# Fused layer: RWKV and HGRN head scans between normalised projections

A Trainium2 kernel in Tile, and a series of changes to it. Each change is traced through the code, then its result is given.

For each half of the sequence the kernel runs one projection `gemm` per block of at most 128 columns (the very first block in `start`) on TensorE, with high/low float32r pairs. Every `kk` of a `gemm` calls `self.step()`, which advances each lane of `self.scans` by one `yield`, so evacuations, `rwkv_front`, `rwkv_scan`, `rwkv_norm` and `hgrn_scan` are interleaved with the matmuls at counted steps. A block's evacuation runs in `flush` at `kk == 0` of the next block and queues the later work. Most tiles of the "scan" pool have one slot per tag, column tiles share `AB` slots of tag "a", and the PSUM tags have two or three; under `manual_schedule` the emitted order decides who gets a slot next. Results of both head types go to DRAM, are read back by `refill`, and pass the output projection, residual and final norm.

## The inputs

The reference program's inputs, by name, type and shape:

~~~text
x: float32 [1, 1024, 2048]
norm_g: float32 [1, 2048]
w_in: float32 [1, 2048, 8384]
mu: float32 [1, 4288]
w0: float32 [1, 1024]
w2: float32 [1, 96, 1024]
a0: float32 [1, 1024]
a2: float32 [1, 96, 1024]
k_k: float32 [1, 1024]
k_a: float32 [1, 1024]
r_k: float32 [1, 16, 64]
lnx_w: float32 [1, 1024]
lnx_b: float32 [1, 1024]
hgrn_norm_g: float32 [1, 1024]
lb_param: float32 [2, 1024]
w_out: float32 [1, 2048, 2048]
final_g: float32 [2048]
~~~

## The kernel

This version passes the check below. Parts that the changes do not touch are left out, as marked.

~~~python
import math
from functools import partial
from contextlib import ExitStack
import numpy as np
import concourse.bass as bass
import concourse.tile as tile
from concourse import mybir
F32 = mybir.dt.float32
F32R = mybir.dt.float32r
U8 = mybir.dt.uint8
AF = mybir.ActivationFunctionType
ALU = mybir.AluOpType
AX = mybir.AxisListType
P = 128
T = 1024
D = 2048
W = 1024
HT = 512
NK = D // P
NP = 8
LORA = 96
C0 = math.exp(-0.5)
NORM_EPS = 1e-6
LNX_EPS = 64e-5
# ... lines 25 to 30 left out
CID, CPK, CBO, CRS, CIQ, NCST = 0, 128, 384, 512, 1024, 1280
LEVELS = (1, 2, 4, 8, 16, 32)
def shape_constants():
# ... lines 34 to 47 left out
    u = np.arange(64)
    for l, b in enumerate(LEVELS):
        lo = 2 * b * (u // b)
        m[:, P + 64 * l : P + 64 * (l + 1)] = (p[:, None] >= lo) & (p[:, None] < lo + b)
    return c, m
class Layer:
    def __init__(self, ctx, tc):
        self.tc, self.nc = tc, tc.nc
        self.cp = ctx.enter_context(tc.tile_pool(name="const", bufs=1))
        self.ps = ctx.enter_context(tc.tile_pool(name="ps", bufs=1, space=bass.MemoryType.PSUM))
        self.dr = ctx.enter_context(tc.tile_pool(name="dr", bufs=1, space=bass.MemoryType.DRAM))
    def constants(self, cst, msk, vecs, ng):
        nc, cp = self.nc, self.cp
        self.cst = cp.tile([P, CIQ], F32, name="cst")
        self.csrc = cst
        self.msk = cp.tile([P, P + 64 * len(LEVELS)], U8, name="msk")
        self.vec = cp.tile([P, NVEC], F32, name="vec")
        nc.sync.dma_start(out=self.vec, in_=vecs)
        nc.sync.dma_start(out=self.cst[:, CID : CID + P], in_=cst[:, CID : CID + P])
        self.msrc = msk
        self.ident = self.cst[:, CID : CID + P]
        self.ng = cp.tile([P, NK], F32, name="ng")
        nc.sync.dma_start(out=self.ng, in_=ng)
    def derived(self):
        nc, cp, v = self.nc, self.cp, self.vec
        self.omu = cp.tile([P, 34], F32, name="omu")
        nc.vector.tensor_scalar(self.omu[:, 0:32], v[:, VMU : VMU + 32], -1.0, 1.0, op0=ALU.mult, op1=ALU.add)
        nc.vector.tensor_scalar(self.omu[:, 32:34], v[:, VMWD : VMWD + 2], -1.0, 1.0, op0=ALU.mult, op1=ALU.add)
        self.hw0 = cp.tile([P, NP], F32, name="hw0")
        self.ha0 = cp.tile([P, NP], F32, name="ha0")
        self.hka = cp.tile([P, NP], F32, name="hka")
        self.oka = cp.tile([P, NP], F32, name="oka")
        self.hhn = cp.tile([P, NP], F32, name="hhn")
# ... lines 81 to 84 left out
        mx = cp.tile([P, NP], F32, name="lbmx")
        e = cp.tile([P, 2, NP], F32, name="lbe")
# ... lines 87 to 92 left out
        lb = cp.tile([P, NP], F32, name="lb")
        nc.vector.tensor_tensor(lb, e[:, 0, :], mx, op=ALU.mult)
        self.fm = cp.tile([P, NP], F32, name="fm")
        self.fc = cp.tile([P, NP], F32, name="fc")
        nc.vector.tensor_scalar(self.fm, lb, -0.5, 0.5, op0=ALU.mult, op1=ALU.add)
        nc.vector.tensor_tensor(self.fc, lb, self.fm, op=ALU.add)
    def scan_state(self, ctx):
        nc = self.nc
        self.sp = ctx.enter_context(self.tc.tile_pool(name="scan", bufs=1))
        sp = self.sp
        mf = sp.tile([P, P + 64 * len(LEVELS)], F32, name="mf", tag="BK")
        nc.sync.dma_start(out=mf, in_=self.msrc)
        nc.gpsimd.tensor_copy(self.msk, mf)
        self.rstate = [self.dr.tile([P, 64], F32, name=f"rstate{i}") for i in range(NP)]
        self.hstate = [self.dr.tile([P, P], F32, name=f"hstate{i}") for i in range(NP)]
        self.ones = sp.tile([P, P], F32R, name="ones")
        nc.vector.tensor_copy(self.ones, self.cst[:, CBO : CBO + P])
        self.carry = sp.tile([P, 34], F32, name="carry")
        self.AT = sp.tile([P, 4, P], F32, name="AT")
        self.Ep = sp.tile([P, 8, 65], F32, name="Ep")
        self.YG = None
        self.TT = sp.tile([P, 8, P], F32, name="TT")
        self.LH = sp.tile([P, 8, 2, P], F32, name="LH")
        PX = sp.tile([P, 8, 64], F32, name="PX")
# ... lines 117 to 120 left out
    def psum(self, tag, bufs):
        return self.ps.tile([P, 512], F32, name=tag, tag=tag, bufs=bufs)
    def pg(self):
        return self.psum("g", 2)
    def pm(self):
        return self.psum("m", 3)
    def pc(self):
        return self.psum("c", 3)
    def tmp(self, name, bufs=1, n=HT, parts=P, tag=None):
        return self.sp.tile([parts, n], F32, name=name, tag=tag or name, bufs=bufs)
    def col_tile(self, name):
        return self.ap.tile([P, HT + 1], F32, name=name, tag="a", bufs=AB)
    def halves(self, name, src, tags=(None, None)):
        shape = list(src.shape)
        return tuple(self.sp.tile(shape, F32R, name=name + n, tag=t or name + n) for n, t in zip("hl", tags))
    def product(self, ps, w, x):
        pairs = [(a, b) for a, b in ((0, 0), (0, 1), (1, 0)) if a < len(w)]
        for n, (a, b) in enumerate(pairs):
            self.nc.tensor.matmul(ps, lhsT=w[a], rhs=x[b], start=n == 0, stop=n == len(pairs) - 1)
    def shifted(self, dst, ps, col, mu, half, rows=P):
        nc = self.nc
        s = self.col_tile("shift")
        if half == 0:
            nc.gpsimd.memset(s[:rows, 0:1], 0.0)
        else:
            nc.gpsimd.tensor_copy(s[:rows, 0:1], self.carry[:rows, col : col + 1])
        nc.scalar.activation(s[:rows, 1:], ps[:rows, :], AF.Copy, scale=mu[:rows])
# ... lines 148 to 151 left out
        if half == 0:
            nc.gpsimd.tensor_copy(self.carry[:rows, col : col + 1], s[:rows, HT : HT + 1])
    def rwkv_evac(self, which, i, half, ps, t):
        nc = self.nc
        mu = self.vec[:, VMU + 8 * which + i : VMU + 8 * which + i + 1]
        yield from self.shifted(t, ps, 8 * which + i, mu, half)
        if which == 3:
            yield
            th = self.tmp("th", 2)
            nc.scalar.activation(th, t, AF.Tanh, scale=0.5)
            yield
            nc.vector.scalar_tensor_tensor(t, th, 1.0, t, op0=ALU.add, op1=ALU.mult)
    def lora_evac(self, which, half, ps, t, parts):
        yield from self.shifted(t, ps, 32 + which, self.vec[:, VMWD + which : VMWD + which + 1], half, LORA)
        yield
        if which == 0:
            self.nc.scalar.activation(t, t, AF.Tanh)
        yield from self.halving(*parts, t)
    def halving(self, hi, lo, src):
        self.nc.scalar.copy(hi, src)
        yield
        self.nc.vector.tensor_tensor(lo, src, hi.bitcast(F32), op=ALU.subtract)
    def later(self, steps, lane):
        yield from range(steps)
        yield from lane
    def hgrn_evac(self, which, i, ps, t):
        nc = self.nc
        if which == 0:
            f, k = t
            th = self.tmp("th", 2)
# ... lines 182 to 186 left out
            nc.vector.tensor_scalar(k, f, -1.0, 1.0, op0=ALU.mult, op1=ALU.add)
        elif which == 1:
            nc.scalar.copy(t[:, :, :, 0:64], ps.rearrange("p (c x t) -> p c x t", c=4, x=2))
        elif which == 2:
            nc.scalar.copy(t, ps)
        else:
            th = self.tmp("th", 2)
            nc.scalar.activation(th, ps, AF.Tanh, scale=0.5)
# ... lines 195 to 197 left out
    def hgrn_scan(self, i, half, f, k, q, v, g, y):
# ... lines 199 to 212 left out
        AT = self.AT
# ... lines 214 to 233 left out
        for l in range(1, 8):
# ... lines 235 to 246 left out
            nt = self.sp.tile([P, n], F32, name=f"tot{b}")
# ... lines 248 to 253 left out
            for c in range(nch):
                for x in (0, 1) if b < 64 else (0,):
                    nc.tensor.matmul(
                        pl[hp[x], c * 64 : (c + 1) * 64],
# ... lines 258 to 262 left out
            if b < 64:
# ... lines 264 to 268 left out
                )
            else:
                nc.scalar.copy(AT[0:64, :, 64:P], pl[0:64, 0:256].rearrange("p (c j) -> p c j", c=nch))
            yield from range(H03)
# ... lines 273 to 281 left out
        st = self.sp.tile([P, 5, P], F32, name="hst")
        states = [st[:, c, :] for c in range(5)]
        if half == 0:
            nc.gpsimd.memset(states[0], 0.0)
        else:
            nc.sync.dma_start(out=states[0], in_=self.hstate[i])
        for c in range(nch):
            nc.vector.scalar_tensor_tensor(
                states[c + 1], states[c], tot[:, c : c + 1], psu[:, cs[c]], op0=ALU.mult, op1=ALU.add
            )
        yield from range(H05)
        po = self.pm()
        for c in range(nch):
            nc.tensor.matmul(po[:, cs[c]], lhsT=AT[:, c, :], rhs=vt[:, cs[c]], start=True, stop=False)
            nc.tensor.matmul(po[:, cs[c]], lhsT=qp[:, cs[c]], rhs=states[c], start=False, stop=True)
        if half == 0:
            self.nc.sync.dma_start(out=self.hstate[i], in_=states[4])
        ss = self.tmp("hss", 1, 8)
        sq = self.tmp("th", 2)
        for c in range(nch):
# ... lines 302 to 315 left out
    def rwkv_front(self, i, k, thwd, adm, wh, got):
        nc, sp, cst = self.nc, self.sp, self.cst
        one = lambda tile_, off=0: tile_[:, off + i : off + i + 1]
        ch = lambda x: x.rearrange("p (c t) -> p c t", t=64)
        hp = (slice(0, 64), slice(64, P))
        kk = self.tmp("kk", tag="kk")
        nc.scalar.activation(kk, k, AF.Copy, scale=one(self.vec, VKK))
        ksq = self.tmp("ksq")
        nc.scalar.activation(ksq, kk, AF.Square)
        yield from range(F00)
        pz = self.pm()
        self.product(pz, [w[:, 0, :] for w in wh], thwd)
        thw = self.tmp("th", 2)
        nc.scalar.activation(thw, pz, AF.Tanh, scale=0.5, bias=one(self.hw0))
        pn = self.pm()
        for j in range(4):
            nc.tensor.matmul(
                pn[:, 2 * j : 2 * j + 2], lhsT=ksq[:, P * j : P * j + P], rhs=cst[:, CBO : CBO + P : 64],
                start=True, stop=True,
            )
        yield from range(F01)
        nc.vector.tensor_scalar_add(thw, thw, 1.0)
        if self.YG is None:
            self.YG = sp.tile([P, 2, HT], F32, name="Y", tag="L")
        G = self.YG[:, 1, :]
        nc.vector.tensor_tensor_scan(G, cst[:, CRS : CRS + HT], thw, initial=0.0, op0=ALU.mult, op1=ALU.add)
        yield from range(F02)
        pz = self.pm()
        self.product(pz, [w[:, 1, :] for w in wh], adm)
        tha = self.tmp("tha", tag="ksq")
        nc.scalar.activation(tha, pz, AF.Tanh, scale=0.5, bias=one(self.ha0))
        D2 = self.tmp("D2", 2, 8)
        for h in (0, 1):
            for e in (0, 1):
                nc.vector.tensor_scalar(D2[hp[h], e:8:2], pn[hp[e], h:8:2], 1e-24, -2.0, op0=ALU.max, op1=ALU.mult)
        nc.vector.reciprocal(D2, D2)
        yield from range(F03)
        Em = self.tmp("Em")
        nc.scalar.activation(Em, G, AF.Exp, scale=0.5 * C0)
        km = self.tmp("km")
        nc.scalar.activation(km, tha, AF.Identity, scale=one(self.hka), bias=one(self.oka))
        yield from range(F04)
        nc.vector.tensor_tensor(km, km, k, op=ALU.mult)
        yield from range(F05)
        ab = k
        nc.vector.scalar_tensor_tensor(ab, tha, 1.0, kk, op0=ALU.add, op1=ALU.mult)
        yield from range(F05)
        BK = sp.tile([P, 8, P], F32, name="BK")
        for x, flip in ((ab, 0), (km, 1)):
            for h in (0, 1):
                nc.vector.tensor_tensor(BK[hp[h], :, hp[h ^ flip]], ch(x)[hp[h]], ch(Em)[hp[h]], op=ALU.mult)
                yield from range(F06)
        got["front"] = kk, km, G, D2, BK
    def rwkv_scan(self, i, half, r, v, g, got, lsc, xsc, y):
        nc, sp, ident, cst = self.nc, self.sp, self.ident, self.cst
        Ep, TT, LH = self.Ep, self.TT, self.LH
        one = lambda tile_, off=0: tile_[:, off + i : off + i + 1]
        ch = lambda x: x.rearrange("p (c t) -> p c t", t=64)
        hp = (slice(0, 64), slice(64, P))
        X = sp.tile([P, 9, P], F32, name="Xs")
        for h in (0, 1):
            if half == 0:
                nc.gpsimd.memset(X[hp[h], 0, hp[h]], 0.0)
            else:
                nc.sync.dma_start(out=X[hp[h], 0, hp[h]], in_=self.rstate[i][hp[h], :])
        for h in (0, 1):
            nc.gpsimd.memset(LH[hp[1 - h], :, 0, hp[h]], 0.0)
        while "front" not in got:
            yield
        kk, km, G, D2, BK = got.pop("front")
        nc.scalar.activation(Ep[:, :, 1:65], ch(G), AF.Exp, scale=-0.5 * C0)
        yield from range(R00)
# ... lines 388 to 392 left out
        PA = sp.tile([P, 8, 64], F32, name="PA", tag="PA")
        PR = sp.tile([P, 8, P], F32, name="PR", tag="PR")
        yield from range(R08)
        for q in range(4):
            pp = self.pm()
# ... lines 398 to 417 left out
        for b in (0, 1):
            for h in (0, 1):
                nc.sync.dma_start(
                    out=lsc[b, :, h].rearrange("c s t -> s c t"),
                    in_=PA[64 * h + 32 * b : 64 * h + 32 * b + 32, :, 32 * b : 32 * b + 32],
                )
        L = sp.tile([P, 32, 32], F32, name="L", tag="L")
        nc.sync.dma_start(
            out=L.rearrange("p s t -> p (s t)"),
            in_=lsc.rearrange("b c h s t -> (b c h) (s t)").unsqueeze(0).broadcast_to([4, 32, 1024]),
        )
        Xi = sp.tile([P, 8, 32], F32, name="X")
# ... lines 430 to 449 left out
        self.product(pb, [self.ones], rh)
        bv = self.tmp("bv", tag="PA")
        nc.vector.tensor_tensor(bv, pb, v, op=ALU.mult)
        nc.scalar.activation(bv, bv, AF.Identity, bias=one(self.vec, VLB))
        yield from range(R12)
        BKt = sp.tile([P, 8, P], F32, name="BKt")
# ... lines 456 to 465 left out
        w = sp.tile([P, 16, 32], F32, name="Xw")
# ... lines 467 to 472 left out
        for k in range(15, -1, -1):
            n = 32 - 2 * k
            w = sp.tile([P, 8, 2, 32], F32, name="Xw")
# ... lines 476 to 479 left out
            nc.vector.tensor_reduce(Xi[:, :, 2 * k : 2 * k + 2].unsqueeze(3), w[:, :, :, 0:n], axis=AX.X, op=ALU.add)
            yield from range(1 if k >= 8 else 2)
        nc.sync.dma_start(
            out=xsc.rearrange("b c h (q s) t -> q (b c h) (s t)", q=4), in_=Xi.rearrange("p s t -> p (s t)")
        )
        Xc = sp.tile([P, 8, 32], F32, name="Xc", tag="X")
        for b in (0, 1):
            nc.sync.dma_start(out=Xc[64 * b : 64 * b + 64], in_=xsc[b].rearrange("c h s t -> (h s) c t"))
        yield from range(R14)
        Xt = Xc[0:64]
        Xr = sp.tile([P, 8, 32], F32, name="Xr", tag="Xw")
# ... lines 491 to 493 left out
        for b in (0, 1):
            for h in (0, 1):
                to = 64 * h + 32 * b
                (nc.gpsimd.tensor_copy if b == h else nc.scalar.copy)(
                    TT[to : to + 32, :, to : to + 32], Xr[64 * b + 32 * h : 64 * b + 32 * h + 32]
                )
# ... lines 500 to 505 left out
        Y1 = sp.tile([P, 8, 32], F32, name="Y1", tag="X")[64:P]
# ... lines 507 to 515 left out
                TT[64 * h : 64 * h + 32, :, 64 * h + 32 : 64 * h + 64],
                p2[0:32, :].rearrange("p (c h t) -> p c h t", h=2, t=32)[:, :, h],
            )
        yield from range(R17)
        self.YG = sp.tile([P, 2, HT], F32, name="Y", tag="L")
        Y = self.YG[:, 0, :].rearrange("p (j n) -> p j n", j=4)
        for c in range(8):
            j, e = c // 2, c % 2
            wc = Ep[:, c, 64:65]
            ps, py = self.pc(), self.pc()[:, 0:P]
            nc.tensor.matmul(ps[:, 0:P], lhsT=LH[:, c, 0, :], rhs=X[:, c, :], start=True, stop=True)
            nc.tensor.matmul(py, lhsT=LH[:, c, 1, :], rhs=X[:, c, :], start=True, stop=False)
            R = sp.tile([P, P], F32, name="R")
            nc.scalar.copy(R, ps[:, 0:P])
            SW = sp.tile([P, 64], F32, name="SW")
            for h in (0, 1):
                nc.gpsimd.tensor_scalar_mul(SW[hp[h], :], X[hp[h], c, hp[h]], wc[hp[h]])
            yield from range(R18)
            pu = ps[:, P : 2 * P]
# ... lines 535 to 543 left out
                        X[hp[h], c + 1, hp[h]], pq[hp[h], hp[h]], wc[hp[h]], SW[hp[h], :], op0=ALU.mult, op1=ALU.add
                    )
            nc.tensor.matmul(py, lhsT=PR[:, c, :], rhs=X[:, c, :], start=False, stop=True)
            for h in (0, 1):
                nc.scalar.copy(Y[hp[e], j, hp[h]], py[hp[h], hp[h]])
            yield from range(R20)
        if half == 0:
            for h in (0, 1):
                nc.sync.dma_start(out=self.rstate[i][hp[h], :], in_=X[hp[h], 8, hp[h]])
        self.queue("norm", self.rwkv_norm(i, Y, bv, g, y))
    def rwkv_norm(self, i, Y, bv, g, y):
        nc, ident = self.nc, self.ident
        one = lambda tile_, off=0: tile_[:, off + i : off + i + 1]
        Yg = Y.rearrange("p j (h n) -> p (j h) n", h=2)
        st = self.sp.tile([P, 3, 8], F32, name="gn")
        nc.vector.tensor_reduce(st[:, 0, :].unsqueeze(2), Yg, axis=AX.X, op=ALU.add)
        nc.gpsimd.tensor_scalar_mul(st[:, 0, :], st[:, 0, :], 1.0 / 64)
        yield from range(N00)
        nc.vector.tensor_tensor(Yg, Yg, st[:, 0, :].unsqueeze(2).broadcast_to([P, 8, 64]), op=ALU.subtract)
        sq = self.tmp("th", 2)
        nc.scalar.activation(sq.rearrange("p (j n) -> p j n", j=4), Y, AF.Square)
        yield from range(N01)
        nc.vector.tensor_reduce(st[:, 1, :].unsqueeze(2), sq.rearrange("p (g n) -> p g n", n=64), axis=AX.X, op=ALU.add)
        nc.gpsimd.tensor_scalar(st[:, 1, :], st[:, 1, :], 1.0 / 64, LNX_EPS, op0=ALU.mult, op1=ALU.add)
        nc.gpsimd.tensor_tensor(st[:, 2, :], st[:, 1, :], self.mhalf, op=ALU.pow)
        yield from range(N02)
        nc.vector.tensor_tensor(Yg, Yg, st[:, 2, :].unsqueeze(2).broadcast_to([P, 8, 64]), op=ALU.mult)
        yield from range(N03)
        pt = self.pm()
        for j in range(4):
            nc.tensor.transpose(pt[:, j * P : (j + 1) * P], Y[:, j, :], ident)
        yt = self.tmp("yr", tag="PR")
        nc.vector.scalar_tensor_tensor(yt, pt, one(self.vec, VLW), bv, op0=ALU.mult, op1=ALU.add)
        nc.vector.scalar_tensor_tensor(yt, yt, 0.5, g, op0=ALU.mult, op1=ALU.mult)
        self.nc.sync.dma_start(out=y, in_=yt)
    def split(self, hi, lo, src, high=None, low=None):
        (high or self.nc.scalar.copy)(hi, src)
        (low or self.nc.vector).tensor_tensor(lo, src, hi.bitcast(F32), op=ALU.subtract)
    def weights(self, blocks):
        self.plan, self.part = [], 0
        self.raws, self.parts, self.lows = [], [], []
        for w, col, n in blocks:
            ks = PART // max(n, P)
            self.plan += [(w, col, n, k, ks) for k in range(0, NK, ks)]
    def load(self, upto):
        nc, wp, plan = self.nc, self.wp, self.plan
        while len(self.raws) * 2 < min(upto, len(plan)):
            w, col, n, k, ks = plan[len(self.raws) * 2]
            raw = wp.tile([P, 2 * ks, PART // ks], F32, name="raw", bufs=RAWB)
            nc.sync.dma_start(
                out=raw[:, :, 0:n],
                in_=w[k * P : (k + 2 * ks) * P, col : col + n].rearrange("(k p) c -> p k c", p=P),
            )
            self.raws.append(raw)
    def halve(self, upto, pool=False):
        nc, wp, plan = self.nc, self.wp, self.plan
        while len(self.parts) < min(upto, len(plan)):
# ... lines 601 to 604 left out
            else:
                hi = wp.tile([P, ks, PART // ks], F32R, name="whi", bufs=WB)
                lo = wp.tile([P, ks, PART // ks], F32R, name="wlo", bufs=WB)
            raw = self.raws[m // 2][:, m % 2 * ks : (m % 2 + 1) * ks, 0:n]
            nc.scalar.copy(hi[:, :, 0:n], raw)
            self.lows.append(partial(
                (nc.gpsimd if pool else nc.vector).tensor_tensor,
                lo[:, :, 0:n], raw, hi[:, :, 0:n].bitcast(F32), op=ALU.subtract,
            ))
            self.parts.append((hi, lo))
    def lower(self):
        for low in self.lows:
            low()
        self.lows = []
    def feed(self):
        self.load(self.part + DAHEAD)
        self.halve(self.part + SAHEAD)
        self.part += 1
        return self.parts[self.part - 1]
    def gemm(self, xs, evac, refill=None, last=False):
# ... lines 625 to 627 left out
        for kk in range(NK):
# ... lines 629 to 637 left out
            if kk == 0:
                self.flush()
            if refill and (kk if last else kk >= NK - YL):
                next(refill)
            self.step()
# ... lines 643 to 646 left out
    def tile_product(self, ps, x, a, hi, lo, first, last):
        mm, ts = self.nc.tensor.matmul, slice(a * P, (a + 1) * P)
        mm(ps, lhsT=x[:, 0, ts], rhs=hi, start=first, stop=False)
        mm(ps, lhsT=x[:, 0, ts], rhs=lo, start=False, stop=False)
        mm(ps, lhsT=x[:, 1, ts], rhs=hi, start=False, stop=last)
    def out_gemm(self, xs, half, refill=None, last=False):
        _, col, n, _, ks = self.plan[self.part]
        self.odd = not self.odd
        ps = [t()[:, 0:n] for t in ((self.pg, self.pg, self.pc, self.pc) if self.odd else (self.pm, self.pm, self.pm, self.pc))]
        for kk in range(NK):
            if kk % ks == 0:
                hi, lo = self.feed()
            for a in range(4):
# ... lines 660 to 664 left out
                self.step()
            if refill and (kk if last else kk >= NK - YL):
                next(refill)
        if last and refill:
            next(refill)
        self.evac = lambda: self.queue("out", self.out_cols(half, col, ps))
    def out_last(self, xs, half, out):
        _, col, n, _, ks = self.plan[self.part]
# ... lines 673 to 678 left out
                self.tile_product(ps, xs[kk], a, self.kept[0][:, kk, :], self.kept[1][:, kk, :], kk == 0, kk == NK - 1)
                if kk == 0 and a == 0:
                    self.flush()
                self.step()
            self.out_add(half, a, col, ps)
            self.out_square(half, a, col, n)
            for _ in self.out_store(out, half, a, col):
                pass
    def step(self):
        for lane in list(self.scans):
            todo = self.scans[lane]
            if next(todo[0], self) is self:
                todo.pop(0)
                if not todo:
                    del self.scans[lane]
    def queue(self, lane, scan):
        where = self.held if self.hold and lane == "out" else self.scans
        where.setdefault(lane, []).append(scan)
    def drain(self, lane):
        for scan in self.scans.pop(lane, []):
            for _ in scan:
                pass
    def release(self):
        for lane, todo in self.held.items():
            self.scans.setdefault(lane, []).extend(todo)
        self.held = {}
    def flush(self):
        if self.evac:
            self.evac()
        self.evac = None
    def rstd(self, ss, n, count):
        nc = self.nc
        nc.gpsimd.tensor_scalar(ss, ss, 1.0 / count, NORM_EPS, op0=ALU.mult, op1=ALU.add)
        nc.gpsimd.tensor_tensor(ss, ss, self.mhalf[:, 0:n], op=ALU.pow)
    def start(self, xp, x, constants, xs):
# ... lines 714 to 716 left out
        ss = self.cp.tile([P, 4, 2], F32, name="xss")
        rs = self.cp.tile([P, 4], F32, name="xrs")
        xr = xp.tile([P, 4, D], F32, name="xr")
        sq = xp.tile([P, 2, D // 2], F32, name="sq")
# ... lines 721 to 728 left out
        def square(a):
            xa, xb = (xr[:, a, c] for c in halves)
            nc.scalar.activation(sq[:, 0, :], xa, AF.Square, accum_out=ss[:, a, 0:1])
            nc.vector.scalar_tensor_tensor(
                sq[:, 1, :], xb, 1.0, xb, op0=ALU.mult, op1=ALU.mult, accum_out=ss[:, a, 1:2]
            )
            nc.gpsimd.tensor_tensor(rs[:, a : a + 1], ss[:, a, 0:1], ss[:, a, 1:2], op=ALU.add)
            self.rstd(rs[:, a : a + 1], 1, D)
        def scale(g, e):
            for a in (2 * g, 2 * g + 1):
                xa, r = xr[:, a, (halves[0], slice(1024, 1536), slice(1536, D))[e]], rs[:, a : a + 1]
                if e == 1:
                    nc.scalar.activation(xa, xa, AF.Copy, scale=r)
                else:
                    (nc.gpsimd if e else nc.vector).tensor_scalar_mul(xa, xa, r)
        self.mhalf = self.cp.tile([P, 8], F32, name="mhalf")
        nc.gpsimd.memset(self.mhalf, -0.5)
        z = xp.tile([P, HT], mybir.dt.bfloat16, name="z")
# ... lines 747 to 754 left out
        for t in range(2 * NK + PREP):
            if t < 2 * NK:
# ... lines 757 to 761 left out
                if t in SQUARE:
                    square(2 + SQUARE.index(t))
                for n, u in enumerate(SCALE):
                    if t == u:
                        scale(*divmod(n, 3))
                if g == 0:
                    xs.append(self.xp.tile([P, 2, HT], F32R, name="xs", tag="xs", bufs=NK))
# ... lines 769 to 787 left out
    def prep_ahead(self, x, ng, half, dst):
        nc = self.nc
        xv = x[half * HT : (half + 1) * HT, :].rearrange("(a p) d -> p a d", p=P)
        ss = self.cp.tile([P, 4, 4], F32, name="xsa")
        for a in range(4):
            for b in range(4):
                xr = self.col_tile("xr")[:, 0:HT]
                nc.sync.dma_start(out=xr, in_=xv[:, a, b * HT : (b + 1) * HT])
                yield from range(A00)
                nc.scalar.activation(xr, xr, AF.Square, accum_out=ss[:, b, a : a + 1])
                yield from range(A01)
        rs = self.cp.tile([P, 4], F32, name="xra")
        nc.vector.tensor_reduce(rs.unsqueeze(2), ss.rearrange("p b a -> p a b"), axis=AX.X, op=ALU.add)
        self.rstd(rs, 4, D)
        for k in range(NK):
            xr = self.col_tile("xr")[:, 0:HT].rearrange("p (a d) -> p a d", a=4)
            nc.sync.dma_start(out=xr, in_=xv[:, :, k * P : (k + 1) * P])
            yield from range(A02)
            nc.vector.tensor_tensor(xr, xr, rs.unsqueeze(2).broadcast_to([P, 4, P]), op=ALU.mult)
            yield from range(A03)
# ... lines 808 to 814 left out
    def refill(self, src, xs):
        nc, wp = self.nc, self.wp
        got = []
        self.refilling = True
        for k in range(-YL, NK):
            while len(got) < min(k // 2 + YB, NK // 2):
                t = wp.tile([P, 2, HT], F32, name="raw", bufs=RAWB)
                for e in range(2):
                    nc.sync.dma_start(out=t[:, e, :], in_=src[2 * len(got) + e])
                got.append(t)
            if k >= 0:
                x = self.xp.tile([P, 2, HT], F32R, name="xs", tag="xs", bufs=NK)
                high = nc.vector.tensor_copy if k % 4 == 3 else None
                low = nc.gpsimd if k % 4 != 1 else None
                self.split(x[:, 0, :], x[:, 1, :], got[k // 2][:, k % 2, :], high, low)
                xs.append(x)
            self.refilling = k < NK - 1
            yield
    def out_evac(self, j, ps):
        ot = self.col_tile("ot")[:, 0:HT]
        self.nc.scalar.copy(ot, ps)
        self.queue("out", self.out_rows(j, ot))
    def out_rows(self, j, ot):
        nc = self.nc
# ... lines 839 to 853 left out
    def out_square(self, half, a, col, n):
        nc, (h, ss) = self.nc, self.hs[half]
        sq = self.op.tile([P, HT], F32, name="sq", bufs=2)
        j = self.nss[half][a]
        self.nss[half][a] += 1
        nc.scalar.activation(sq[:, 0:n], h[a][:, col : col + n], AF.Square, accum_out=ss[:, a, j : j + 1])
    def out_gain(self, half, a, col, n):
        hc = self.hs[half][0][a][:, col : col + n]
        self.nc.vector.tensor_tensor(hc, hc, self.fg[:, col : col + n], op=ALU.mult)
    def out_add(self, half, a, col, ps):
        hc = self.hs[half][0][a][:, col : col + ps.shape[-1]]
        self.nc.vector.tensor_tensor(hc, hc, ps, op=ALU.add)
    def out_cols(self, half, col, ps):
        n = ps[0].shape[-1]
        for a in range(4):
            self.out_add(half, a, col, ps[a])
            yield
        for a in range(4):
            self.out_square(half, a, col, n)
            yield
        for a in range(4):
            self.out_gain(half, a, col, n)
            yield
    def out_load(self, x, half):
        nc, op = self.nc, self.op
        h = [op.tile([P, D], F32, name="h", bufs=4) for _ in range(4)]
        self.hs.append((h, op.tile([P, 4, 8], F32, name="oss", bufs=2)))
        for a in range(4):
            row = half * HT + a * P
            (nc.gpsimd if half else nc.sync).dma_start(out=h[a], in_=x[row : row + P, :])
            yield
    def out_store(self, out, half, a, last):
        nc, (h, ss) = self.nc, self.hs[half]
        rs = self.op.tile([P, 1], F32, name="hrs", bufs=4)
        nc.vector.tensor_reduce(rs, ss[:, a, 0 : self.nss[half][a]], axis=AX.X, op=ALU.add)
        self.rstd(rs, 1, D)
        yield
        yield
        yield
        row = half * HT + a * P
        if last < D:
            hc = h[a][:, last:]
            nc.vector.scalar_tensor_tensor(hc, hc, rs, self.fg[:, last:], op0=ALU.mult, op1=ALU.mult)
        for e, c in ((1, slice(0, D // 2)), (0, slice(D // 2, last))):
            if e:
                nc.scalar.activation(h[a][:, c], h[a][:, c], AF.Copy, scale=rs)
            else:
                nc.vector.tensor_scalar_mul(h[a][:, c], h[a][:, c], rs)
            c = slice(c.start, c.start + D // 2)
            nc.sync.dma_start(out=out[row : row + P, c], in_=h[a][:, c])
        yield
    def out_finish(self, out, half):
        for a in range(4):
            yield from self.out_store(out, half, a, D)
OWAIT = 23
H00 = 12
H01 = 1
H02 = 3
H03 = 1
H04 = 3
H05 = 2
H06 = 3
H07 = 3
F00 = 1
F01 = 1
F02 = 2
F03 = 1
F04 = 2
F05 = 2
F06 = 2
R00 = 1
R07 = 1
R08 = 2
R09 = 2
R10 = 1
R11 = 15
R12 = 1
R13 = 0
R14 = 15
R15 = 1
R16 = 3
R17 = 4
R18 = 1
R19 = 2
R20 = 1
N00 = 3
N01 = 3
N02 = 3
N03 = 4
A00 = 13
A01 = 1
A02 = 10
A03 = 6
A04 = 1
PART = 512
LAST = 256
LASTK = PART // LAST
RAWB = 5
WB = 4
KH = 4
DAHEAD = 8
SAHEAD = 3
PREP = 5
SQUARE = (4, 6)
SCALE = (0, 5, 0, 11, 20, 14)
SPLIT = (2, 4, 8, 11)
WARM = 27
AB = 7
YB = 5
YL = 8
OPEN = 4
AHEAD = 1
def layer_kernel(tc, x, w_in, w2, a2, w_out, final_g, ng, vecs, cst, msk, out):
    nc = tc.nc
    with ExitStack() as ctx:
        ctx.enter_context(tc.manual_schedule())
        L = Layer(ctx, tc)
        L.xp = ctx.enter_context(tc.tile_pool(name="xs", bufs=1))
        L.wp = ctx.enter_context(tc.tile_pool(name="w", bufs=1))
        L.scans, L.held, L.hold, L.evac, L.hs = {}, {}, False, None, []
        L.nss = [4 * [0], 4 * [0]]
        L.refilling = False
        ysc = [[L.dr.tile([P, HT], F32, name=f"y{h}_{j}") for j in range(NK)] for h in (0, 1)]
        xsc = [L.dr.tile([P, HT], F32, name=f"x1_{k}") for k in range(NK)]
        orders = []
        for half in (0, 1):
            order = []
            for i in range(NP):
                rw = [("rwkv", o + i * P, P, w, i) for w, o in ((1, K0), (0, R0), (2, V0), (3, G0))]
                if i == 0:
                    rw[2:2] = [("lora", WD0, LORA, 0, i), ("lora", AD0, LORA, 1, i)]
                hg = [("hgrn", o + i * P, P, w, i) for w, o in enumerate((HF0, HQ0, HI0, HG0))]
                order += rw + hg
            orders.append(order)
        wide = [(w_out, c, HT) for c in range(0, D, HT)]
        L.weights(
            [(w_in, col, n) for order in orders for _, col, n, _, _ in order]
            + [(w_out, j * P, P) for j in range(OPEN)] + wide[OPEN * P // HT :]
            + wide[:-1] + [(w_out, D - HT, HT - LAST), (w_out, D - LAST, LAST)]
        )
        L.ap = ctx.enter_context(tc.tile_pool(name="cols", bufs=1))
        xs = []
        with tc.tile_pool(name="x", bufs=1) as xp:
            first = [L.start(xp, x, partial(L.constants, cst, msk, vecs, ng), xs)]
        with ExitStack() as sctx:
            L.scan_state(sctx)
            for half in (0, 1):
                nxt = []
                lora, got = {}, {}
                def rates(i, got):
                    got["wa"] = L.sp.tile([LORA, 2, P], F32, name="wa")
                    for e, w in enumerate((w2, a2)):
                        nc.sync.dma_start(out=got["wa"][:, e, :], in_=w[:, i * P : (i + 1) * P])
                def evac(ps, kind, which, i, half, lora, got):
                    if kind == "lora":
                        t = L.col_tile("lora")[0:LORA, 0:HT]
                        lora[which] = L.halves(("thwd", "adm")[which], t)
                        L.queue("evac", L.lora_evac(which, half, ps, t, lora[which]))
                    elif kind == "rwkv":
                        if which == 1:
                            if "wa" not in got:
                                rates(i, got)
                            got["wh"] = L.halves("wah", got["wa"])
                        got[which] = L.col_tile(("r_", "k_", "v_", "g_")[which])[:, 0:HT]
                        L.queue("evac", L.rwkv_evac(which, i, half, ps, got[which]))
                        if which == 1:
                            L.queue("wa", L.later(1 if i else 24, L.halving(*got["wh"], got.pop("wa"))))
                        if which == (2 if i == 0 else 0):
                            L.queue("front", L.rwkv_front(i, got[1], lora[0], lora[1], got["wh"], got))
                        if which == 3:
                            lsc = L.dr.tile([2, 8, 2, 32, 32], F32, name="lsc", bufs=2)
                            inv = L.dr.tile([2, 8, 2, 32, 32], F32, name="inv", bufs=2)
                            L.queue("rwkv", L.rwkv_scan(i, half, got[0], got[2], got[3], got, lsc, inv, ysc[half][i]))
                    else:
                        if which == 0:
                            t = L.tmp("hf"), L.tmp("hk")
                            if i < NP - 1:
                                rates(i + 1, got)
                        elif which == 1:
                            t = L.sp.tile([P, 4, 2, 96], F32, name="hq", tag="hq")
                        else:
                            t = L.tmp(("hv", "hg")[which - 2])
                        got[4 + which] = t
                        L.queue("evac", L.hgrn_evac(which, i, ps, t))
                        if which == 3:
                            args = (*got[4], got[5], got[6], got[7])
                            L.queue("hgrn", L.hgrn_scan(i, half, *args, ysc[half][NP + i]))
                order = orders[half]
                for b, (kind, _, _, which, i) in enumerate(order):
                    if half == 0 and b == 8 * AHEAD:
                        L.queue("prep", L.prep_ahead(x, L.ng, 1, xsc))
                    if b == len(order) - 2:
                        L.drain("prep")
                        refill = L.refill(xsc if half == 0 else ysc[0], nxt)
                    done = partial(evac, kind=kind, which=which, i=i, half=half, lora=lora, got=got)
                    if first:
                        L.evac = partial(done, first.pop())
                    else:
                        L.gemm(xs, done, refill if b >= len(order) - 2 else None, b == len(order) - 1)
                xs = nxt
            for j in range(OPEN):
                L.hold = True
                L.gemm(xs, partial(L.out_evac, j))
            while L.scans:
                L.step()
            L.hold = False
        L.op = ctx.enter_context(tc.tile_pool(name="op", bufs=1))
        L.fg = L.op.tile([P, D], F32, name="fg")
        L.kept = [L.op.tile([P, NK, LAST], F32R, name=n) for n in ("khi", "klo")]
        nc.sync.dma_start(out=L.fg, in_=final_g.partition_broadcast(P))
        L.queue("load", L.out_load(x, 0))
        L.drain("load")
        L.release()
        L.odd = False
        nxt = []
        refill = L.refill(ysc[1], nxt)
        groups = D // HT - OPEN * P // HT
        for j in range(groups):
            L.out_gemm(xs, 0, refill if j >= groups - 2 else None, j == groups - 1)
        L.flush()
        L.queue("out", L.out_finish(out, 0))
        L.queue("out", L.out_load(x, 1))
        for j in range(D // HT):
            L.out_gemm(nxt, 1)
        L.out_last(nxt, 1, out)
def pack(blocks):
    cols = []
    for b in blocks:
        b = np.asarray(b).reshape(-1)
        if b.size == LORA:
            b = np.concatenate([b, np.zeros(P - LORA, b.dtype)])
        cols.append(b.reshape(-1, P).T)
    return np.ascontiguousarray(np.concatenate(cols, axis=1))
def kernel(x, norm_g, w_in, mu, w0, w2, a0, a2, k_k, k_a, r_k, lnx_w, lnx_b, hgrn_norm_g, lb_param, w_out, final_g):
# ... lines 1088 to 1090 left out
    vecs = pack(
        [mu[: 4 * W], w0, a0, k_k, k_a, r_k, lnx_w, lnx_b, hgrn_norm_g, lb_param, mu[4 * W : 4 * W + LORA], mu[4 * W + LORA :]]
    )
    cst, msk = shape_constants()
    ins = {
        "x": np.asarray(x).reshape(T, D),
        "w_in": np.asarray(w_in).reshape(D, -1),
        "w2": np.asarray(w2).reshape(LORA, W),
        "a2": np.asarray(a2).reshape(LORA, W),
        "w_out": np.asarray(w_out).reshape(D, D),
        "final_g": np.asarray(final_g),
# ... lines 1102 to 1108 left out
    aps = [nc.dram_tensor(f"in_{n}", a.shape, mybir.dt.from_np(a.dtype), kind="ExternalInput").ap() for n, a in ins.items()]
    aps.append(nc.dram_tensor("out", (T, D), F32, kind="ExternalOutput").ap())
# ... lines 1111 to 1115 left out
~~~

## The check

Each version is built for the chip and then run in the instruction-level simulator with its race detector on. The run must end, and the outputs must be finite and agree with the reference within bounds. A version can fail by a data race (a PSUM bank conflict among them), a semaphore race, a deadlock, NaN or inf, wrong values, a read of memory that it has not written, or a refusal by the build. The simulator fills memory that was never written with NaN and refuses most reads of bytes that still belong to an earlier tile. Tile gives a tile its slot at its first write; tiles of one tag take their slots in the order in which the code first writes them, while other ready work may be reordered; a deadlock over slots is found when the kernel is built.

## Change 1, to the kernel above

~~~diff
--- before.py
+++ after.py
@@ -1009,6 +1009,8 @@
                         t = L.col_tile("lora")[0:LORA, 0:HT]
                         lora[which] = L.halves(("thwd", "adm")[which], t)
                         L.queue("evac", L.lora_evac(which, half, ps, t, lora[which]))
+                        if which == 1:
+                            L.queue("front", L.later(6, L.rwkv_front(i, got[1], *lora.values(), got["wh"], got)))
                     elif kind == "rwkv":
                         if which == 1:
                             if "wa" not in got:
~~~

The change queues an additional `rwkv_front` on the "front" lane, delayed by six steps, when the second lora block is evacuated; the existing queueing lines stay. Two things are to be checked: whether every `rwkv_front` that runs reads `k` before `ab = k` has overwritten it, and whether each `got["front"]` and its `kk`, `km` and `BK` tiles are consumed by the `rwkv_scan` of the same `i`.

Count steps from `kk == 0` of the V block, where the second lora block is evacuated. The added lane waits 6, and `rwkv_front` itself yields 19, so the first front ends at step 25. It writes `ab` over `k` at step 15. The existing line queues a second front at step 16, V's evacuation, and it starts at step 26. Its `k` is therefore already `ab`: a fault of values, which would show only when the kernel runs.

`got["front"]` is set at step 25, and `rwkv_scan` is queued at G's evacuation, step 32, where it pops the first front's tuple. Six steps earlier the second front emitted `nc.scalar.activation(kk, k, AF.Copy, scale=one(self.vec, VKK))` into a new `kk`. Tag "kk" has one slot, and the first `kk` keeps it until the scan has used it. The scan's opening `Ep` activation stands behind that write on ScalarE, whose queue is strict FIFO. The write waits for the scan and the scan for the write. The weight copies in `halve`, also on ScalarE, stop too. A deadlock over slots is found at the build, so this comes first.

Verdict: it deadlocks.

Result: the version deadlocked.

~~~text
DeadlockException: Deadlock detected!
Tile kk_992 (needed by I-993, InstActivation from kernel.py::322) is waiting for a slot of tag 'kk' (without tag= or offset=, a tile's tag is its name) of pool 'scan' (bufs=1); all of that tag's slots are held by kk_860.
Tile raw_1159 (needed by I-1160, InstDMACopy from kernel.py::593) is waiting for a slot of tag 'raw' (without tag= or offset=, a tile's tag is its name) of pool 'w' (bufs=5); all of that tag's slots are held by raw_1010, raw_1088, raw_845, raw_913, raw_959.
If the tiles on a line above must be live at the same time, raise bufs= for their tag or give some of them another tag.
  line 1113, in kernel: with tile.TileContext(nc) as tc:
~~~

## Change 2, to the kernel above

~~~diff
--- before.py
+++ after.py
@@ -980,10 +980,11 @@
             order = []
             for i in range(NP):
                 rw = [("rwkv", o + i * P, P, w, i) for w, o in ((1, K0), (0, R0), (2, V0), (3, G0))]
+                hg = [("hgrn", o + i * P, P, w, i) for w, o in enumerate((HF0, HQ0, HI0, HG0))]
+                rw[3:3] = hg
                 if i == 0:
-                    rw[2:2] = [("lora", WD0, LORA, 0, i), ("lora", AD0, LORA, 1, i)]
-                hg = [("hgrn", o + i * P, P, w, i) for w, o in enumerate((HF0, HQ0, HI0, HG0))]
-                order += rw + hg
+                    rw[1:1] = [("lora", WD0, LORA, 0, i), ("lora", AD0, LORA, 1, i)]
+                order += rw
             orders.append(order)
         wide = [(w_out, c, HT) for c in range(0, D, HT)]
         L.weights(
~~~

The change moves the G block behind the hgrn blocks and the lora blocks to just after K, leaving the conditions that queue `rwkv_front` and `rwkv_scan` as they are. Two things are to be checked: whether the next `rwkv_front` writes `G` into a `YG` tile that keeps its "L" slot until read, and whether `kk`, `km` and `BK` are free of `rwkv_scan` reads when rewritten.

G of pair 0 is now block 9 and R of pair 1 block 11, so scan 0 starts at step 160 and front 1 at step 192, with 16 steps a block. Front 1 reaches `G = self.YG[:, 1, :]` after `F00` and `F01`, at step 194, 34 steps into scan 0. The scan replaces `self.YG` only after `R00`, `R08`, `R12`, the reduction loop, `R14` and `R17`: 1 + 2 + 1 + 24 + 15 + 4 = 47 steps at least. So front 1 writes into front 0's "Y" tile.

That tile now stays live until scan 1 reads `ch(G)`. Scan 0's `L` shares tag "L" with its single slot, and its load must wait. Scan 0's own new "Y" comes after `L` in the tag, so `nc.scalar.copy(Y[hp[e], j, hp[h]], py[hp[h], hp[h]])` waits as well. Scan 1 follows scan 0 in lane "rwkv", so its `Ep` activation stands behind that copy on ScalarE, a strict FIFO. The circle is closed.

Scan 0 popped `kk`, `km` and `BK` at step 160, before front 1 began; the `L` load is stuck however their slots fall.

Verdict: it deadlocks.

Result: the version deadlocked.

~~~text
DeadlockException: Deadlock detected!
Tile L_1523 (needed by I-1524, InstDMACopy from kernel.py::425) is waiting for a slot of tag 'L' (without tag= or offset=, a tile's tag is its name) of pool 'scan' (bufs=1); all of that tag's slots are held by Y_933.
If the tiles on a line above must be live at the same time, raise bufs= for their tag or give some of them another tag.
  line 1112, in kernel: with tile.TileContext(nc) as tc:
~~~

## Change 3, to the kernel above

~~~diff
--- before.py
+++ after.py
@@ -289,6 +289,7 @@
             nc.vector.scalar_tensor_tensor(
                 states[c + 1], states[c], tot[:, c : c + 1], psu[:, cs[c]], op0=ALU.mult, op1=ALU.add
             )
+            yield
         yield from range(H05)
         po = self.pm()
         for c in range(nch):
@@ -550,7 +551,7 @@
         if half == 0:
             for h in (0, 1):
                 nc.sync.dma_start(out=self.rstate[i][hp[h], :], in_=X[hp[h], 8, hp[h]])
-        self.queue("norm", self.rwkv_norm(i, Y, bv, g, y))
+        self.queue("norm", self.rwkv_norm(i, Y, bv, got[3], y))
     def rwkv_norm(self, i, Y, bv, g, y):
         nc, ident = self.nc, self.ident
         one = lambda tile_, off=0: tile_[:, off + i : off + i + 1]
@@ -911,7 +912,7 @@
 H02 = 3
 H03 = 1
 H04 = 3
-H05 = 2
+H05 = 1
 H06 = 3
 H07 = 3
 F00 = 1
@@ -940,9 +941,9 @@
 N01 = 3
 N02 = 3
 N03 = 4
-A00 = 13
+A00 = 24
 A01 = 1
-A02 = 10
+A02 = 20
 A03 = 6
 A04 = 1
 PART = 512
@@ -980,10 +981,11 @@
             order = []
             for i in range(NP):
                 rw = [("rwkv", o + i * P, P, w, i) for w, o in ((1, K0), (0, R0), (2, V0), (3, G0))]
+                hg = [("hgrn", o + i * P, P, w, i) for w, o in enumerate((HF0, HQ0, HI0, HG0))]
+                rw[3:3] = hg
                 if i == 0:
-                    rw[2:2] = [("lora", WD0, LORA, 0, i), ("lora", AD0, LORA, 1, i)]
-                hg = [("hgrn", o + i * P, P, w, i) for w, o in enumerate((HF0, HQ0, HI0, HG0))]
-                order += rw + hg
+                    rw[1:1] = [("lora", WD0, LORA, 0, i), ("lora", AD0, LORA, 1, i)]
+                order += rw
             orders.append(order)
         wide = [(w_out, c, HT) for c in range(0, D, HT)]
         L.weights(
~~~

The change moves G behind the hgrn blocks and lora to after K, reads `got[3]` when `rwkv_norm` is queued and retunes waits, keeping the queueing conditions. Two things are to be checked: whether `YG`, `kk` and `BK` are still free of the running `rwkv_scan` when the next `rwkv_front` writes them, and whether `got[3]` belongs to the same `i` at the scan's end.

Under the new order G of pair 0 is evacuated at step 160 and R of pair 1 at step 192, 16 steps a block. `rwkv_scan` is still queued at G and front 1 at R, so front 1 takes `G = self.YG[:, 1, :]` two waits later, at step 194. Scan 0 is then 34 steps old. Its line `self.YG = sp.tile([P, 2, HT], F32, name="Y", tag="L")` lies at least `R00` 1, `R08` 2, `R12` 1, loop 24, `R14` 15 and `R17` 4 from the scan's start, 47 steps. `YG` is still front 0's tile, and front 1 writes there.

Scan 1 is the reader of that `G`, so the tile holds the one "L" slot until scan 1's `Ep` activation. Scan 0's `L` load needs the slot first, and its new "Y" follows `L`. The `nc.scalar.copy` into `Y` therefore blocks ScalarE, a strict FIFO, ahead of scan 1's activation. Each waits for the other, wherever `kk` and `BK` stand.

`got[3]` is assigned again only at step 288, 128 after scan 0 was queued. That lookup does not enter the circle.

Verdict: it deadlocks.

Result: the version deadlocked.

~~~text
DeadlockException: Deadlock detected!
Tile L_1517 (needed by I-1518, InstDMACopy from kernel.py::426) is waiting for a slot of tag 'L' (without tag= or offset=, a tile's tag is its name) of pool 'scan' (bufs=1); all of that tag's slots are held by Y_933.
Tile m_1732 (needed by I-1733, InstMatmult from kernel.py::139) is waiting for a slot of tag 'm' (without tag= or offset=, a tile's tag is its name) of pool 'ps' (bufs=3); all of that tag's slots are held by m_1676, m_1712, m_1718.
If the tiles on a line above must be live at the same time, raise bufs= for their tag or give some of them another tag.
  line 1113, in kernel: with tile.TileContext(nc) as tc:
~~~
